# A change to a kernel

A Trainium2 kernel in raw Bass. Each change is traced through the code before it is run; then its result is given, and at the end why.

## The inputs

From the reference program:

~~~python
D_MODEL = 1024
BATCH = 1
SEQ = 256
DEPTH = 2
CTX_LEN = 256
GRID_W = 64
N_EVEN = (DEPTH + 1) // 2
N_ODD = DEPTH // 2
A_GROUPS = 4
A_GROUP_DIM = 128
A_WIDTH = A_GROUPS * A_GROUP_DIM
A_CHUNK = 128
B_HEADS = 4
B_HEAD_DIM = 128
B_WIDTH = B_HEADS * B_HEAD_DIM
B_CONV = 3
GDN_CHUNK = 64
AB_SPLITS = (A_WIDTH, 2 * A_WIDTH, 2 * A_WIDTH + 3 * B_WIDTH, 2 * A_WIDTH + 4 * B_WIDTH,
             2 * A_WIDTH + 4 * B_WIDTH + 2 * B_HEADS)
AB_IN = 2 * A_WIDTH + 4 * B_WIDTH + 4 * B_HEADS
AB_MIX = A_WIDTH + B_WIDTH
C_HEADS = 8
C_NOPE = 128
C_ROPE = 64
C_VDIM = 128
C_Q_LORA = 384
C_KV_LORA = 256
C_IN = C_Q_LORA + C_KV_LORA + C_ROPE
Q_BLOCK = 128
ROPE_THETA = 10000.0
D_FF = 2816
FFN_CONV = 3
EPS = 1e-6
DEPTH_2 = 1
HEAD_DIM = 64
MIX_WIDTH = D_MODEL
N_HEADS_A = (MIX_WIDTH // 2) // HEAD_DIM
N_HEADS_B = (MIX_WIDTH // 2) // HEAD_DIM
D_NOPE = HEAD_DIM
D_ROPE = HEAD_DIM // 2
KV_RANK = 2 * HEAD_DIM
V_DIM = HEAD_DIM
IDX_HEADS = 8
IDX_DIM = HEAD_DIM
TOPK_MAX = 256
def setup_inputs(seed=0):
    out = dict(first_inputs(seed))
    for name, value in second_inputs(seed + 1).items():
        if name != "x":
            out[name + "_2"] = value
    return out
def setup_inputs(seed=0):
    import zlib
    import numpy as np
    out = dict(_drawn_inputs(seed))
    spreads = {}
    factors = {'a_ln_g': 5.429,
     'a_ln_b': 7.828,
     'b_norm_g': 3.759,
     'mla_q_norm_g': 8.0,
     'mla_kv_norm_g': 4.925,
     'kv_norm_g_2': 8.0,
     'norm_cross_g_2': 8.0,
     'norm_mem_g_2': 8.0,
     'norm_mlp_g_2': 9.67,
     'norm_final_g_2': 7.434}
    for name, (base, spread) in spreads.items():
        noise = np.random.default_rng([zlib.crc32(name.encode()), seed]).standard_normal(out[name].shape)
        drawn = base * np.exp(spread * noise) if base else spread * noise
        out[name] = __import__('jax').numpy.asarray(drawn.astype(out[name].dtype))
    for name, factor in factors.items():
        out[name] = (out[name] * factor).astype(out[name].dtype)
    return out
~~~

## The kernel

This version passes the check below. Parts that the changes do not touch are left out, as marked.

~~~python
from contextlib import ExitStack
import concourse.bass as bass
from concourse import mybir
P = 128
D = 1024
KC = D // P
SEQ = 256
T2 = 2 * SEQ
D_FF = 2816
FC = D_FF // P
D_FF_2 = 4096
HEADS = 4
# ... lines 13 to 214 left out
def two_blocks_kernel(nc, x_in, mem_in, a_head, a_stream, w_stream, cols, gdn_tables, late_tables, ident, ws_t, bs_row, ln_rows, w_uk, w_uv, out):
# ... lines 216 to 219 left out
    with ctx:
# ... lines 221 to 378 left out
        def col(name, j=0):
            return C[:, COL_AT[name] + j:COL_AT[name] + j + 1]
        def gtab(name, j=0):
            return GTAB[:, GDN_AT[name] + j * P:GDN_AT[name] + (j + 1) * P]
        def ltab(name, j=0, w=SEQ):
            return LTAB[:, LATE_AT[name] + j * w:LATE_AT[name] + (j + 1) * w]
        def sem(name):
            return ctx.enter_context(nc.semaphore(name))
        cols_in, x_ready, gdn_in, ws_in, late_in, uk_in, mem_ready, out_done = map(
            sem, ("cols_in", "x_ready", "gdn_in", "ws_in", "late_in", "uk_in", "mem_ready", "out_done"))
        a_first = [sem(f"a_first{i}") for i in range(4)]
        w_landed = [sem(f"w_landed{i}") for i in range(4)]
        a_landed = [sem(f"a_landed{i}") for i in range(2)]
        w_high, w_low, pe_done, tile_out, a_used = map(sem, ("w_high_ready", "w_low_ready", "pe_done", "tile_out", "a_used"))
        cond_ready, mod_ready, init, m_sum, m_rows, m_done = map(
            sem, ("cond_ready", "mod_ready", "init", "m_sum", "m_rows", "m_done"))
        m_acc = [sem(f"m_acc_{engine}") for engine in ("gpsimd", "vector")]
        n_sq, n_early, n_ss, n_root, n_std, n_bc, n_xn, n_hi, n_lo = map(sem, ("n_sq", "n_early", "n_ss", "n_root", "n_std", "n_bc", "n_xn", "n_hi", "n_lo"))
        conv_mid, conv_done, silu_done, act_done, act_hi, act_lo = map(sem, ("conv_mid", "conv_done", "silu_done", "act_done", "act_hi", "act_lo"))
        dve_step, act_step = sem("dve_step"), sem("act_step")
        names = ("l2_sq l2_ss l2_root l2_std l2_bc l2_done g_rows g_in g_soft g_tr g_tok g_cs g_cum g_exp g_be gb_r gb_d gb_e gb_at gb_q gb_k "
                 "gv_t gv_vb gv_k lv_ct lv_m lv_m1 lv_x lv_tu uw_ready u_out w_out s_init on_sq on_ss on_root on_std on_bc on_n on_y on_hi y_b "
                 "vt_t vt_out ln_mean ln_sq ln_std ln_r ln_n ln_g ln_v sp_s sp_y sp_hi y_a").split()
        G = {n: sem(n) for n in names}
        sc_w, sc_v, sc_s, sc_state = ([sem(f"{n}{d}") for d in range(2)] for n in ("scan_w", "scan_v", "scan_s", "scan_state"))
        names = ("rp_m rp_d at_s at_m at_p at_n at_t at_pt at_o at_hi at_y ol_out ol_o ix_l ix_r ix_a am_ready we_t we_ready ct_t ct_out "
                 "ql_m ql_out").split()
        A = {n: sem(n) for n in names}
        class Layer:
            def __init__(self, name, heads, key_tiles, per_group, a0, e0, masked, scale):
                self.name, self.heads, self.kt, self.per, self.a0, self.e0 = name, heads, key_tiles, per_group, a0, e0
                self.n, self.masked, self.scale = 2 * heads, masked, scale
                self.groups = self.n // per_group
                self.banks = BK[0:2] if masked else [BK[0], BK[1], PL[0]]
                self.lag = per_group + (5 if name == "dsa" else 3)
                self.steps = self.n - per_group + self.lag + 1
        MLA = Layer("mla", 8, 4, 2, 0, 0, False, 192 ** -0.5)
        DSA = Layer("dsa", 8, 2, 4, 16, 8, True, 96 ** -0.5)
        DIL = Layer("dil", 8, 2, 4, 32, 12, True, 64 ** -0.5)
        CRS = Layer("cross", 4, 2, 2, 48, 16, False, 256 ** -0.5)
        LAT = slice(SEQ, T2)
        CTX = slice(0, SEQ)
        ROPE1 = [(MQ[:, 8 + i, :], T0["uq"] + 8 + i, "m") for i in range(4)] + [(KR[:, LAT], T0["in1"] + 5, "m")]
        ROPE2 = [(PJ[:, i, :], T0["in2"] + i, "32" if i in (4, 5, 7) else "64") for i in (10, 11, 12, 13, 8, 4, 5, 7, *range(14, 22))]
        SIDE = 16
        ROTATE_AT = {j: [r for r in (2 * j, 2 * j + 1) if r < len(ROPE2)] for j in range(SIDE)}
        INDEX_AT, TOP_AT, LATENT_AT = range(4, 8), range(8, 16), range(10, 14)
        def chunk_place(st, k, d):
            c = k if d == 0 else 3 - k
            return c, (c // 2) * 2 + d, 64 * (c % 2)
        def q_decayed(st, q):
            tl, d = q // 2, q % 2
            at = st * SEQ + tl * P
            return QG0[:, tl, :, :] if d == 0 else QKV[:, 0:HEADS, at:at + P]
        def squares(name, k):
            width = NORMS[NORM_I[name]][2]
            if name == "n1_1":
                return SQN[:, k, :]
            return TMP[:, k, :] if width == T2 else TMP[:, k, SEQ:T2]
        TURNS = [(3, 6), (13, 16)]
        LEVELS = [(lev, q) for lev in range(6) for q in range(4)]
        block = ctx.enter_context(nc.Block())
        @block.tensor
        def _(pe):
            mm = nc.tensor.matmul
            def mm3(out_, wh, wl, xh, xl, first, last):
                mm(out_, wh, xh, start=first, stop=False)
                mm(out_, wh, xl, start=False, stop=False)
                return mm(out_, wl, xh, start=False, stop=last)
            def weights(n, off=0):
                pe.wait_ge(w_low, n + 1 + off)
            def free_bank(t, off=0):
                pe.wait_ge(tile_out, t + 1 + off)
            def tile(n, t, x, width, off=0):
                weights(n, off)
                free_bank(t, off)
                for k in range(KC):
                    w = slice(k * P, (k + 1) * P)
                    last = mm3(PL[t % 2][:, 0:width], wh(n)[:, w], wl(n)[:, w], HH[:, k, x], HL[:, k, x], k == 0, k == KC - 1)
                last.then_inc(pe_done, 1)
# ... lines 459 to 470 stand in the diff
                            last = mm3(PL[(t + j) % 2][:, 0:width], wh(n + j)[:, w], wl(n + j)[:, w], HH[:, k, x], HL[:, k, x], k == 0, k == KC - 1)
                            if k == KC - 1:
                                last.then_inc(pe_done, 1)
            def mod_pair(h, acc, b, at, off=0):
                for s in range(2):
                    pe.wait_ge(m_acc[s], 1 - s + PAIR_OPS[s] * (h + 1 + off))
                for j in range(2):
                    for s in range(2):
                        c = 2 * (2 * h + j - at) + s + 4 * off
                        last = mm(BK[b][:, ds(c, 1)], acc[:, h % 2, s, j * P:(j + 1) * P], ONES[:, 0:1], start=True, stop=True)
                last.then_inc(m_done, 1)
            def norm_sum(name):
                _, nch, width = NORMS[NORM_I[name]]
                chunks = [0, *range(EARLY, nch)] if name in SUMMED else range(nch)
                for k in chunks:
                    if name in SUMMED and k == 0:
                        pe.wait_ge(n_early, (EARLY - 1) * (SUMMED.index(name) + 1))
                    else:
                        pe.wait_ge(n_sq, NORM_C0[name] + k + 1)
                    for t in range(width // P):
                        last = mm(SUMS[t][:, 0:1], squares(name, k)[:, t * P:(t + 1) * P], ONES[:, 0:1], start=(k == 0), stop=(k == nch - 1))
                last.then_inc(n_ss, 1)
            def norm_spread(name):
                pe.wait_ge(n_std, NORM_I[name] + 1)
                for t in range(NORMS[NORM_I[name]][2] // P):
                    last = mm(BK[0][:, t * P:(t + 1) * P], STD[:, 8 + t:9 + t].to_broadcast([P, P]), ID[:], start=True, stop=True)
                last.then_inc(n_bc, 1)
            def norm(name):
                norm_sum(name)
                norm_spread(name)
            pe.wait_ge(init, 1)
            pe.wait_ge(cond_ready, 1)
            for g in range(4):
                pe.wait_ge(a_first[g], 16)
                for k in range(KC):
                    at = COL_AT["cond"] + 2 * k
                    last = mm(MROWS[g][0:2, :], C[:, at:at + 2], A16[:, 4 * g + k // 2, k % 2 * 512:(k % 2 + 1) * 512], start=(k == 0), stop=(k == KC - 1))
                last.then_inc(m_sum, 1)
                if g == 0:
                    norm_sum("n1_0")
            pe.wait_ge(cols_in, 32)
            for m in range(A_FIRST):
                pe.wait_ge(m_rows, m // 4 + 1)
                nc.tensor.transpose(BK[1][:, 2 * m:2 * m + 2], MR[0:2, m // 4, m % 4 * P:(m % 4 + 1) * P], ID[0:2, 0:2]).then_inc(a_used, 1)
            norm_spread("n1_0")
            first_tiles("in0", "n1_0", slice(0, T2), T2)
            for s in (2, 3):
                tile(s, s, slice(0, T2), T2)
            mod_pair(0, ACC0, 5, 0)
            with pe.Fori(1, 5) as i:
                for s in range(4):
                    tile(s, s, slice(0, T2), T2, 4 * i)
                    if s % 2:
                        mod_pair((s - 3) // 2, ACC0, 5, 0, 2 * i)
            def lengths(j):
                pe.wait_ge(G["l2_sq"], j + 1)
                for t in range(4):
                    last = mm(BK[0][:, 8 * t + j:8 * t + j + 1], SQL[:, j % 4, t * P:(t + 1) * P], ONES[:, 0:1], start=True, stop=True)
                last.then_inc(G["l2_ss"], 1)
            for t in range(20, 24):
                tile(t, t, slice(0, T2), T2)
                if t % 2:
                    mod_pair((t - 3) // 2, ACC0, 5, 0)
                if t in (20, 22):
                    for j in range(2 * (t - 20), 2 * (t - 20) + 4):
                        lengths(j)
            tile(24, 24, slice(0, T2), T2)
            mod_pair(PAIRS_IN - 1, ACC0, 5, 0)
            pe.wait_ge(G["l2_std"], 1)
            for j in range(8):
                if j >= 4:
                    pe.wait_ge(G["l2_done"], j - 3)
                for t in range(4):
                    last = mm(BK[1 + j % 4][:, t * P:(t + 1) * P], L2[:, 1, 8 * t + j:8 * t + j + 1].to_broadcast([P, P]), ID[:], start=True, stop=True)
                last.then_inc(G["l2_bc"], 1)
            pe.wait_ge(G["g_soft"], 1)
            for t in range(4):
                last = nc.tensor.transpose(BK[0][:, 40 * t:40 * t + 40], GT[0:40, t * P:(t + 1) * P], ID[0:40, 0:40])
            last.then_inc(G["g_tr"], 1)
            pe.wait_ge(G["g_tok"], 1)
# ... lines 551 to 729 left out
            def down(layer, ah, al, width):
                name = f"dn{layer}"
                def one(m, i, per, first):
                    t = T0[name] + m
                    free_bank(t, per * i)
                    for k in range(FC):
                        n, w = B0[name] + 3 * m + k // 8, slice(k % 8 * P, (k % 8 + 1) * P)
                        if k % 8 == 0:
                            weights(n, 3 * per * i)
# ... lines 739 to 774 left out
            def chunks(name, per, xh, xl, ready):
                done = -1
                for m in range(dict((s, n) for s, _, n in STAGES)[name]):
                    t = T0[name] + m
                    free_bank(t)
                    for k in range(per):
                        n, w = B0[name] + (m * per + k) // 8, slice((m * per + k) % 8 * P, ((m * per + k) % 8 + 1) * P)
                        if n != done:
                            weights(n)
# ... lines 784 to 788 left out
            def moving(name, xh, xl, x0, some, toks, per_tile):
                for b in some:
                    n = B0[name] + b
                    weights(n)
                    first, final = b % per_tile == 0, b % per_tile == per_tile - 1
                    for tok in range(toks):
                        t = T0[name] + (b // per_tile) * toks + tok
                        if first:
                            free_bank(t)
# ... lines 798 to 951 left out
            def down2(i):
                for m in range(2):
                    t = T0["dn2"] + m
                    free_bank(t, 2 * i)
                    for k in range(32):
                        n, w = B0["dn2"] + 4 * m + k // 8, slice(k % 8 * P, (k % 8 + 1) * P)
                        if k % 8 == 0:
                            weights(n, 8 * i)
# ... lines 960 to 1131 left out
        def norm_dst(name, k, low):
            if name in NORM_OUT:
                return NORM_OUT[name][low][:, k, :]
            x = CTX if name == "mem" else LAT if NORMS[NORM_I[name]][2] == SEQ else slice(0, T2)
            return (HL if low else HH)[:, k, x]
# ... lines 1137 to 1139 left out
        def _(act):
            f = nc.scalar.activation
            steps = [0]
            def link(ins):
                steps[0] += 1
                ins.then_inc(act_step, 1)
                act.wait_ge(act_step, steps[0])
            def split(n, off=0):
                if n >= NBLK:
                    return
                act.wait_ge(w_landed[n % 4], 16 * (n // 4 + 1) + 4 * off)
                if n >= 2:
                    act.wait_ge(pe_done, DONE_BLOCK[slot_before(n)] + off)
                f(wh(n), RAW[:, n % 4, :], ACT.Copy).then_inc(w_high, 1)
            def done(t, off=0):
                act.wait_ge(pe_done, DONE_TILE[t] + off)
            def norm_start(name):
                i = NORM_I[name]
                f(SM[:, 32 + i:33 + i], col("one"), ACT.Sqrt)
                if NORM_S0[name]:
                    act.wait_ge(n_lo, NORM_S0[name])
                if i:
                    act.wait_ge(n_xn, NORM_C0[name])
            def square(name, k, ready):
                act.wait_ge(*ready)
                f(squares(name, k), norm_src(name, k), ACT.Square).then_inc(n_sq, 1)
            def norm_root(name):
                i = NORM_I[name]
                width = NORMS[i][2]
                features = {"cq": 384, "ckv": 256, "kv2": 128}.get(name, D)
                act.wait_ge(n_ss, i + 1)
                for t in range(width // P):
                    last = f(STD[:, t:t + 1], SUMS[t][:, 0:1], ACT.Sqrt, scale=1.0 / features, bias=col("eps"))
                last.then_inc(n_root, 1)
            def norm_high(name, some=None):
                _, nch, width = NORMS[NORM_I[name]]
                if name not in SPLIT:
                    return
                for k in some or range(nch):
                    act.wait_ge(n_xn, NORM_C0[name] + k + 1)
                    if name in MODULATED:
                        layer, part = MODULATED[name]
                        act.wait_ge(mod_ready, {"n1_0": 1, "n2_0": 2}.get(name, 3))
                        for x, s in streams(name):
                            last = f(norm_dst(name, k, 0)[:, x], TMP[:, k, x], ACT.Identity, bias=MOD[:, layer, part, k, s:s + 1])
                        last.then_inc(n_hi, 1)
                    else:
                        f(norm_dst(name, k, 0), TMP[:, k, 0:width], ACT.Copy).then_inc(n_hi, 1)
            def norm_end(name):
                norm_root(name)
                norm_high(name)
            def norm(name, ready):
                norm_start(name)
                for k in range(NORMS[NORM_I[name]][1]):
                    square(name, k, ready(k))
                norm_end(name)
            def residuals(name, per, then):
                norm_start(then)
                for m in range(KC):
                    if m:
                        square(then, m - 1, (tile_out, T0[name] + m + 2))
                    for k in range(per):
                        split(B0[name] + per * m + k + lead(name))
                square(then, KC - 1, (tile_out, T0[name] + KC + 2))
                norm_end(then)
            def conv_in(t, k, cv, taps, width, it=0, per=0):
                act.wait_ge(pe_done, DONE_TILE[t] + per * it)
                act.wait_ge(conv_done, cv + k + 1 + per * it)
                n = width // SEQ
                f(XP[:, k % 2, 0:n, 1:SEQ + 1], PL[t % 2][:, 0:width].rearrange("p (s t) -> p s t", s=n), ACT.Copy)
                f(C1[:, k % 2, 0:width], PL[t % 2][:, 0:width], ACT.Identity, scale=C[:, ds(taps + 3 * k + 1 + 3 * per * it, 1)]).then_inc(tile_out, 1)
            act.dma_start(C[:], cols).then_inc(cols_in, 16)
            act.dma_start(ID[:], ident).then_inc(cols_in, 16)
            act.wait_ge(cols_in, 32)
            cond = C[:, COL_AT["cond"]:COL_AT["cond"] + 16]
            f(cond, cond, ACT.Silu).then_inc(cond_ready, 1)
            norm_start("n1_0")
            for k in range(KC):
                square("n1_0", k, (x_ready, 16))
            norm_root("n1_0")
            for g in range(4):
                act.wait_ge(m_sum, g + 1)
                f(MR[0:2, g, :], MROWS[g][0:2, :], ACT.Copy).then_inc(m_rows, 1)
# ... lines 1223 to 1230 stand in the diff
                    done(s, 4 * i)
                    f(UVF[:, ds(s * T2 + 4 * T2 * i, T2)], PL[s % 2][:], ACT.Gelu).then_inc(tile_out, 1)
            with act.Fori(0, 3) as i:
                for s in range(4):
                    split(8 + s + 2, 4 * i)
                    conv_in(8 + s, s, 0, COL_AT["bconv"], T2, i, 4)
                    act.wait_ge(conv_done, s + 3 + 4 * i)
                    f(QKVF[:, ds(s * T2 + 4 * T2 * i, T2)], C1[:, s % 2, :], ACT.Silu).then_inc(silu_done, 1)
            act.wait_ge(silu_done, 12)
            for t in range(20, 24):
                split(t + 2)
                if t in (20, 22):
                    for j in range(2 * (t - 20), 2 * (t - 20) + 4):
                        if j >= 4:
                            act.wait_ge(G["l2_ss"], j - 3)
                        f(SQL[:, j % 4, :], QKV[:, j, :], ACT.Square).then_inc(G["l2_sq"], 1)
                done(t)
                f(GATE[:, t - 20, :], PL[t % 2][:], ACT.Silu).then_inc(tile_out, 1)
            act.wait_ge(G["l2_ss"], 8)
            f(L2[:, 0, :], BK[0][:, 0:32], ACT.Sqrt, bias=col("eps")).then_inc(G["l2_root"], 1)
            split(26)
            done(24)
            act.wait_ge(G["g_rows"], 1)
            f(GA[0:8, :], PL[0][0:8, :], ACT.Identity, bias=C[0:8, COL_AT["dt_bias"]:COL_AT["dt_bias"] + 1])
            link(f(GT[32:40, :], PL[0][32:40, :], ACT.Sigmoid))
            f(SM[:, 2:3], col("one"), ACT.Copy).then_inc(tile_out, 1)
            link(f(GB[0:8, :], GA[0:8, :], ACT.Abs))
            link(f(GB[0:8, :], GB[0:8, :], ACT.Exp, scale=-1.0))
            f(SM[0:8, 4:5], C[0:8, COL_AT["a_log"]:COL_AT["a_log"] + 1], ACT.Exp)
            f(GB[0:8, :], GB[0:8, :], ACT.Ln, bias=C[0:8, COL_AT["one"]:COL_AT["one"] + 1]).then_inc(G["g_in"], 1)
            def values(st, k):
                for tl, at in enumerate(TURNS[st]):
                    if k - at in (1, 2):
                        y, d = 2 * st + tl, k - at - 1
                        act.wait_ge(G["gv_t"], y + 1)
                        for h in range(HEADS):
                            last = f(VB[:, 2 * tl + d, h, :], PL[0][:, h * P:(h + 1) * P], ACT.Identity, scale=GTOK[:, y, 32 + 4 * d + h:33 + 4 * d + h])
                        last.then_inc(G["gv_vb"], 1)
            def spatial_gate(k):
                if k in (10, 12):
                    for t in (k - 10, k - 9):
                        act.wait_ge(G["vt_t"], t + 1)
                        f(UV[:, 4:8, t * P:(t + 1) * P], PL[t % 2][:].rearrange("p (a b) -> p a b", a=4), ACT.Copy, accum_out=SM[:, 50 + t:51 + t]).then_inc(G["vt_out"], 1)
                if k in (14, 15):
                    act.wait_ge(G["ln_mean"], 1)
                    for t in (2 * k - 28, 2 * k - 27):
                        if t:
                            act.wait_ge(G["ln_sq"], t)
                        f(STD[:].rearrange("p (a b) -> p a b", a=4), UV[:, 4:8, t * P:(t + 1) * P], ACT.Square, bias=SM[:, 54 + t:55 + t], accum_out=SM[:, 58 + t:59 + t]).then_inc(G["ln_sq"], 1)
                if k == 16:
                    act.wait_ge(G["ln_sq"], 4)
                    f(SM[:, 58:62], SM[:, 58:62], ACT.Sqrt, scale=1.0 / 512, bias=col("eps")).then_inc(G["ln_std"], 1)
            def out_squares(st):
                f(ONQ[:], QKV[:, 8:12, st * SEQ:(st + 1) * SEQ], ACT.Square).then_inc(G["on_sq"], 1)
            def out_root(st):
                act.wait_ge(G["on_ss"], st + 1)
                f(SM[:, 64:72], PL[0][:, 0:8], ACT.Sqrt, scale=1.0 / P, bias=col("eps")).then_inc(G["on_root"], 1)
            def first_outputs(k):
                if k == 4:
                    out_squares(0)
                if k == 7:
                    out_root(0)
            act.wait_ge(G["g_cum"], 1)
            f(EG[:], GC[:, :, :, 0:4], ACT.Exp).then_inc(G["g_exp"], 1)
            act.wait_ge(G["g_cum"], 2)
            f(EK[:], EK[:], ACT.Exp).then_inc(G["g_exp"], 1)
            for st in range(2):
                for q in range(4):
                    z = 4 * st + q
                    act.wait_ge(G["gb_r"], z + 1)
                    if z >= 2:
                        act.wait_ge(G["gb_at"], z - 1)
                        act.wait_ge(G["gb_q"], z - 1)
                    f(ER[:, z % 2, :, :], ROWS[q % 2][0][:].rearrange("p (a b) -> p a b", a=HEADS), ACT.Exp).then_inc(G["gb_e"], 1)
                    act.wait_ge(G["gb_d"], z + 1)
                    f(DT[:, z % 2, :, :], DT[:, z % 2, :, :], ACT.Exp).then_inc(G["gb_e"], 1)
                for k in range(4, 24):
                    act.wait_ge(G["lv_m"], 24 * st + k + 1)
                    if k >= 6:
                        act.wait_ge(G["lv_x"], 20 * st + k - 5)
# ... lines 1311 to 1327 left out
            def up(layer, ah, width):
# ... lines 1329 to 1331 left out
                def more(s, i):
                    split(B0[name] + s + lead(name), 4 * i)
# ... lines 1334 to 1362 left out
            def project(name, evac, loops=2):
                with act.Fori(0, loops) as i:
                    for s in range(4):
                        split(B0[name] + s + lead(name), 4 * i)
# ... lines 1367 to 1374 left out
            split(B0["in1"] + 2)
            for m, o in enumerate([CQ[:, 0, :], CQ[:, 1, :], CQ[:, 2, :], CKV[:, 0, :], CKV[:, 1, :], KR[:]]):
                split(B0["in1"] + m + lead("in1"))
# ... lines 1378 to 1381 left out
            def walk(name, place_of, beside=None):
                nb, nt = next((b, t) for s, b, t in STAGES if s == name)
                events = [(DONE_BLOCK[B0[name] + b], 0, b) for b in range(nb)] + [(DONE_TILE[T0[name] + t], 1, t) for t in range(nt)]
                for _, is_tile, j in sorted(events):
# ... lines 1386 to 1391 left out
                    else:
                        split(B0[name] + j + lead(name))
# ... lines 1394 to 1439 left out
            for m in (20, 21):
                split(B0["in2"] + m + lead("in2"))
# ... lines 1442 to 1445 left out
            for j in range(SIDE):
                if j < 8:
                    split(B0["xk"] + j + lead("xk"))
                    done(T0["xk"] + j)
                    f(KCR[:, j, :], PL[(T0["xk"] + j) % 2][:, 0:SEQ], ACT.Copy).then_inc(tile_out, 1)
                else:
                    split(B0["xv"] + j - 8 + lead("xv"))
# ... lines 1453 to 1477 left out
            with act.Fori(0, 8) as i:
                for s in range(4):
                    split(B0["up2"] + s + lead("up2"), 4 * i)
# ... lines 1481 to 1487 left out
        @block.vector
        def _(dve):
            v = nc.vector
            steps = [0]
            def link(ins):
                steps[0] += 1
                ins.then_inc(dve_step, 1)
                dve.wait_ge(dve_step, steps[0])
            def low(n, off=0):
                if n >= NBLK:
                    return
                dve.wait_ge(w_high, n + 1 + off)
                v.tensor_tensor(wl(n), RAW[:, n % 4, :], wh(n), ALU.subtract).then_inc(w_low, 1)
            def modulation(b, first, n, at=0):
                bias = C[:, COL_AT["ada_b"] + first:COL_AT["ada_b"] + first + n].unsqueeze(2).to_broadcast([P, n, 2])
                o = MODF[:, 2 * first:2 * (first + n)].rearrange("p (m s) -> p m s", s=2)
                return v.tensor_tensor(o, BK[b][:, 2 * at:2 * (at + n)].rearrange("p (m s) -> p m s", s=2), bias, ALU.add)
            def gains(layer, which):
                at = COL_AT["norm1" if which == 0 else "norm2"] + KC * layer
                g = C[:, at:at + KC].unsqueeze(2).to_broadcast([P, KC, 2])
                return v.scalar_tensor_tensor(GM[:, layer, which, :, :], MOD[:, layer, 3 * which + 1, :, :], 1.0, g, ALU.add, ALU.mult)
            def norm_factor(name):
                i = NORM_I[name]
                nt = NORMS[i][2] // P
                dve.wait_ge(n_root, i + 1)
                v.reciprocal(STD[:, 8:8 + nt], STD[:, 0:nt]).then_inc(n_std, 1)
            def norm(name):
                i = NORM_I[name]
                _, nch, width = NORMS[i]
                if name != "n1_0":
                    norm_factor(name)
                dve.wait_ge(n_bc, i + 1)
                layer, part = MODULATED.get(name, (0, 0))
                def low_part(k):
                    dve.wait_ge(n_hi, NORM_S0[name] + k + 1)
                    if name in MODULATED:
                        for x, s in streams(name):
                            last = v.scalar_tensor_tensor(norm_dst(name, k, 1)[:, x], TMP[:, k, x], MOD[:, layer, part, k, s:s + 1], norm_dst(name, k, 0)[:, x],
                                                          ALU.add, ALU.subtract)
                    else:
                        last = v.tensor_tensor(norm_dst(name, k, 1), TMP[:, k, 0:width], norm_dst(name, k, 0), ALU.subtract)
                    last.then_inc(n_lo, 1)
                for k in range(nch):
                    src = norm_src(name, k)
                    o = TMP[:, k, 0:width] if name in SPLIT else src
                    if name in MODULATED:
                        for x, s in streams(name):
                            ins = v.scalar_tensor_tensor(o[:, x], src[:, x], GM[:, layer, part // 3, k, s:s + 1], BK[0][:, x], ALU.mult, ALU.mult)
                    else:
                        gain = {"cq": "mla_q", "ckv": "mla_kv"}.get(name, name)
                        ins = v.scalar_tensor_tensor(o, src, col(gain, k), BK[0][:, 0:width], ALU.mult, ALU.mult)
                    ins.then_inc(n_xn, 1)
                    if name in SPLIT and k:
                        low_part(k - 1)
                if name in SPLIT:
                    low_part(nch - 1)
            def conv(t, k, cv, taps, width, it=0, per=0):
                n = width // SEQ
                o = C1[:, k % 2, 0:width].rearrange("p (s t) -> p s t", s=n)
                dve.wait_ge(tile_out, t + 3 + per * it)
                v.scalar_tensor_tensor(o, XP[:, k % 2, 0:n, 0:SEQ], C[:, ds(taps + 3 * k + 3 * per * it, 1)], o, ALU.mult, ALU.add).then_inc(conv_mid, 1)
                dve.wait_ge(conv_mid, cv + k + 1 + per * it)
                v.scalar_tensor_tensor(o, XP[:, k % 2, 0:n, 2:SEQ + 2], C[:, ds(taps + 3 * k + 2 + 3 * per * it, 1)], o, ALU.mult, ALU.add).then_inc(conv_done, 1)
            def add(name, m, gate, width, it=0, per=0):
                t = T0[name] + m
                blocks = DONE_TILE[T0[name] + 1] - DONE_TILE[T0[name]]
                dve.wait_ge(pe_done, DONE_TILE[t] + blocks * per * it)
                for x, s in ([(CTX, 0), (LAT, 1)] if width == T2 else [(LAT, 1)]):
                    o = XF[:, ds(m * T2 + x.start + per * T2 * it, SEQ)]
                    y = PL[t % 2][:, x if width == T2 else CTX]
                    if gate is None:
                        last = v.tensor_tensor(o, o, y, ALU.add)
                    else:
                        g = MODF[:, ds((gate * KC + m) * 2 + s + 2 * per * it, 1)]
                        last = v.scalar_tensor_tensor(o, y, g, o, ALU.mult, ALU.add)
                last.then_inc(tile_out, 1)
            norm_factor("n1_0")
            dve.wait_ge(cond_ready, 1)
            dve.wait_ge(a_used, A_FIRST)
            link(modulation(1, 0, A_FIRST))
# ... lines 1568 to 1575 stand in the diff
                    dve.wait_ge(m_done, h + 1 + off)
                dve.wait_ge(a_landed[half], 16 * (h + 1) + 16 * off)
                o = acc[:, h % 2, 1, :]
                for k in range(4):
                    n = 4 * half + k
                    if k == 3:
                        dve.wait_ge(m_acc[0], PAIR_OPS[0] * h + (2, 5)[half] + PAIR_OPS[0] * off)
                    w, at = AR[:, half, k * 256:(k + 1) * 256], COL_AT["cond"] + 2 * n + 1
                    if n == 0:
                        ins = v.tensor_scalar(o, w, C[:, at:at + 1], None, ALU.mult)
                    else:
                        dve.wait_ge(m_acc[1], KC * h + n + KC * off)
                        ins = v.scalar_tensor_tensor(o, w, C[:, at:at + 1], o, ALU.mult, ALU.add)
                    ins.then_inc(m_acc[1], 1)
            with dve.Fori(0, 2) as i:
                for s in range(4):
                    low(s + 2, 4 * i)
                    mod_half(s, ACC0, 2 * i)
            with dve.Fori(0, 3) as i:
                for s in range(4):
                    low(8 + s + 2, 4 * i)
                    conv(8 + s, s, 0, COL_AT["bconv"], T2, i, 4)
                    mod_half(8 + s, ACC0, 2 * i)
            for t in range(20, 25):
                low(t + 2)
                if t < 2 * PAIRS_IN:
                    mod_half(t, ACC0)
            dve.wait_ge(G["l2_root"], 1)
            v.reciprocal(L2[:, 1, :], L2[:, 0, :]).then_inc(G["l2_std"], 1)
            dve.wait_ge(m_done, 2 + PAIRS_IN)
            link(modulation(5, A_FIRST, 2 * PAIRS_IN))
            gains(0, 1).then_inc(mod_ready, 1)
            v.memset(GT[:], 0.0).then_inc(G["g_rows"], 1)
            for j in range(8):
                dve.wait_ge(G["l2_bc"], j + 1)
                factor = BK[1 + j % 4][:]
                if j < 4:
                    ins = v.scalar_tensor_tensor(QKV[:, j, :], QKV[:, j, :], P ** -0.5, factor, ALU.mult, ALU.mult)
                else:
                    ins = v.tensor_tensor(QKV[:, j, :], QKV[:, j, :], factor, ALU.mult)
                ins.then_inc(G["l2_done"], 1)
            dve.wait_ge(G["g_in"], 1)
            link(v.scalar_tensor_tensor(GA[0:8, :], GA[0:8, :], 0.0, GB[0:8, :], ALU.max, ALU.add))
            v.tensor_scalar(GT[0:8, :], GA[0:8, :], SM[0:8, 4:5], -1.0, ALU.mult, ALU.mult).then_inc(G["g_soft"], 1)
            dve.wait_ge(G["g_tr"], 1)
            v.tensor_copy(GTOK[:], BK[0][:, 0:160].rearrange("p (t r) -> p t r", t=4)).then_inc(G["g_tok"], 1)
            dve.wait_ge(G["g_cs"], 1)
            v.tensor_copy(GC[:], BK[5][:, 0:64].rearrange("p (t d r) -> p t d r", t=4, d=2)).then_inc(G["g_cum"], 1)
            dve.wait_ge(G["g_cum"], 1)
            v.tensor_tensor(EK[:], GC[:, :, :, 4:8], GC[:, :, :, 0:4], ALU.subtract).then_inc(G["g_cum"], 1)
            dve.wait_ge(G["g_exp"], 1)
            link(v.tensor_tensor(BE[:], EG[:], GTOK[:, :, 32:40].rearrange("p t (d h) -> p t d h", d=2), ALU.mult))
            dve.wait_ge(G["g_exp"], 2)
            dve.wait_ge(gdn_in, 16)
            def keys(st, k):
                for tl, at in enumerate(TURNS[st]):
                    if k - at in (1, 2):
                        y = 2 * st + tl
                        dve.wait_ge(G["gv_t"], y + 1)
                        for d in range(2):
                            o, factor = ((KBG, BE), (KD, EK))[k - at - 1]
                            last = v.tensor_tensor(o[:, 2 * tl + d, :, :], PL[1][:].rearrange("p (a b) -> p a b", a=HEADS),
                                                   factor[:, y, d, :].unsqueeze(2).to_broadcast([P, HEADS, P]), ALU.mult)
                        last.then_inc(G["gv_k"], 1)
            def spatial_gate(k):
                if k == 13:
                    dve.wait_ge(G["vt_out"], 4)
                    v.tensor_scalar(SM[:, 54:58], SM[:, 50:54], -1.0 / 512, None, ALU.mult).then_inc(G["ln_mean"], 1)
                if k == 17:
                    dve.wait_ge(G["ln_std"], 1)
                    v.reciprocal(SM[:, 58:62], SM[:, 58:62]).then_inc(G["ln_r"], 1)
                    dve.wait_ge(G["ln_r"], 1)
                    dve.wait_ge(ws_in, 48)
                if 18 <= k < 22:
                    t = k - 18
                    x = UV[:, 4:8, t * P:(t + 1) * P]
                    v.tensor_scalar(x, x, SM[:, 54 + t:55 + t], SM[:, 58 + t:59 + t], ALU.add, ALU.mult).then_inc(G["ln_n"], 1)
                    dve.wait_ge(G["ln_n"], t + 1)
                    v.tensor_tensor(x, x, LNR[:, 0, :, :], ALU.mult).then_inc(G["ln_g"], 1)
                if k >= 24:
# ... lines 1656 to 1752 left out
            def project(name, width=None, gate=None, loops=2):
                with dve.Fori(0, loops) as i:
                    for s in range(4):
                        if width:
                            add(name, s, gate, width, i, 4)
                        low(B0[name] + s + lead(name), 4 * i)
            def up(layer, ah, al, width):
# ... lines 1760 to 1762 left out
                def more(s, i):
                    low(B0[name] + s + lead(name), 4 * i)
# ... lines 1765 to 1799 left out
            def down(layer, width):
                name = f"dn{layer}"
                if layer == 0:
                    for m in range(KC):
# ... lines 1804 to 1808 left out
                        low(B0[name] + 3 * m + lead(name))
                        low(B0[name] + 3 * m + 1 + lead(name))
                        add(name, m, 5, width)
                        low(B0[name] + 3 * m + 2 + lead(name))
# ... lines 1813 to 1816 left out
                with dve.Fori(0, 2) as i:
                    for m in range(4):
                        for k in range(3):
                            low(B0[name] + 3 * m + k + lead(name), 12 * i)
                        add(name, m, 11, width, i, 4)
            def rest(name):
                for b in range(next(n for s, n, _ in STAGES if s == name)):
                    low(B0[name] + b + lead(name))
# ... lines 1825 to 1832 left out
            low(B0["in1"] + 2)
# ... lines 1834 to 1883 left out
            low(B0["in2"] + 20 + lead("in2"))
            low(B0["in2"] + 21 + lead("in2"))
# ... lines 1886 to 1888 left out
            for j in range(SIDE):
                low((B0["xk"] + j if j < 8 else B0["xv"] + j - 8) + lead("xk"))
# ... lines 1891 to 1925 left out
            with dve.Fori(0, 8) as i:
                for s in range(4):
                    low(B0["up2"] + s + lead("up2"), 4 * i)
# ... lines 1929 to 1935 left out
            with dve.Fori(0, 3) as i:
                for m in range(2):
                    for k in range(4):
                        low(B0["dn2"] + 4 * m + k + lead("dn2"), 8 * i)
                    add("dn2", m, None, SEQ, i, 2)
            for m in (6, 7):
                for k in range(4):
                    low(B0["dn2"] + 4 * m + k + lead("dn2"))
# ... lines 1944 to 1957 left out
~~~

## The check

Each version is built for the chip and then run in the instruction-level simulator with its race detector on. The run must end, and the outputs must be finite and agree with the reference within bounds. A version can fail by a data race, a semaphore race, a deadlock, NaN or inf, wrong values, a read of memory that it has not written, or a refusal by the build. The simulator fills memory that was never written with NaN and refuses most reads of bytes that still belong to an earlier tile.

## Change 1, to the kernel above

~~~diff
--- before.py
+++ after.py
@@ -459,12 +459,12 @@
             def first_tiles(name, norm_name, x, width):
                 n, t = B0[name], T0[name]
                 behind = 3 if lead(name) == 2 else 1
-                for j in range(2):
-                    weights(n + j)
-                    free_bank(t + j)
                 for step in range(KC + behind):
                     for j, k in ((0, step), (1, step - behind)):
                         if 0 <= k < KC:
+                            if k == 0:
+                                weights(n + j)
+                                free_bank(t + j)
                             if j == 0:
                                 pe.wait_ge(n_lo, NORM_S0[norm_name] + k + 1)
                             w = slice(k * P, (k + 1) * P)
@@ -1223,8 +1223,8 @@
             for j in range(2):
                 f(SM[:, j:j + 1], col("one"), ACT.Copy).then_inc(tile_out, 1)
             split(0)
+            split(1)
             norm_high("n1_0")
-            split(1)
             with act.Fori(0, 2) as i:
                 for s in range(4):
                     split(s + 2, 4 * i)
@@ -1568,8 +1568,8 @@
             gains(0, 0).then_inc(mod_ready, 1)
             dve.wait_ge(mod_ready, 1)
             low(0)
+            low(1)
             norm("n1_0")
-            low(1)
             def mod_half(j, acc, off=0):
                 h, half = j // 2, j % 2
                 if half == 0:
~~~

### Trace

1. The hunks, in order.
 - `first_tiles` (PE): `weights(n + j)` and `free_bank(t + j)` move from a loop at the top to just before each tile's k = 0 matmul. Touches waits on `w_low` and `tile_out`, banks PL[t % 2].
 - ACT: `split(1)` moves ahead of `norm_high("n1_0")`. Touches RAW slot 1, wh(1), `w_high`.
 - DVE: `low(1)` moves ahead of `norm("n1_0")`. Touches RAW slot 1, wh(1), wl(1), `w_low`.

2. PE trips for "in0". The ACT loop splits `s + 2` beside tile s, which points to a lead of 2, so behind = 3.
 - Step 0: j = 0, k = 0 waits `w_low >= 1`, `tile_out >= 1`, `n_lo >= 1` (taking NORM_S0 of the first norm as 0), then writes PL[0].
 - Step 3: j = 0 runs k = 3 with `n_lo >= 4`. Then j = 1, k = 0 waits `w_low >= 2`, `tile_out >= 2`, and writes PL[1].
 - Step 7: j = 0 ends with k = 7 after `n_lo >= 8`. Step 10: j = 1 ends.
 Every j still meets its k = 0 before its other k, so no matmul precedes its own weight wait. With behind = 1 the second tile merely starts at step 1. `pe_done` keeps its order.

3. Can PE read unfinished activations now that `w_low >= 2` no longer follows the whole norm? It used to, because `low(1)` came after `norm`. Now tile 0 overlaps the norm. HL chunk k is signalled by `last.then_inc(n_lo, 1)`, and `low_part` first waits `n_hi` at k + 1, so HH chunk k is covered too. `pe.wait_ge(n_lo, NORM_S0[norm_name] + k + 1)` precedes each j = 0 matmul; j = 1 reads the same chunk later on the same queue. Closed.

4. Does tile 0 write PL[0] before its earlier users finish? The two startup `tile_out` increments follow `norm_root` and all four MR copies on ACT. `w_low >= 1` further implies `low(0)`, which waits for `split(0)`, issued after both increments. The Trainium skill calls the ScalarE queue strict FIFO. Reads of SUMS and MROWS are therefore behind PE, whichever banks they name.

5. Is there a bank conflict in the new overlap? DVE's norm reads BK[0] while PE writes PL[0] and PL[1]. BK is indexed to 5 and PL by parity, fitting eight separate banks, though the allocation itself is left out. The collision rule in the Trainium skill's PSUM page is per bank and quadrant, so distinct banks suffice. The BK[1] read by `modulation(1, 0, A_FIRST)` is ended by `link` before `low(0)`. The two accumulation groups are in PL[0] and PL[1], so neither start clears the other's bits.

6. Can the moved conversions deadlock? ACT `split(1)` waits only `w_landed[1] >= 16`, since `n >= 2` is false. DVE `low(1)` waits `w_high >= 2`, which that split supplies without needing the norm. ACT then enters `norm_high`, and DVE enters `norm`, supplying `n_xn`. PE issues `norm_spread("n1_0")` before `first_tiles`, so `n_bc` does not depend on weights. No cycle. The issuing of the block 1 DMA is left out; the printed lines show no dependence of it on the norm.

7. Are wh(1) and wl(1) live under another name at the earlier time? The m_sum waits before `split(1)` finish the A16 reads; `n_ss` finishes the SQN reads. MR's transposes may still run during the split, and only an unseen alias would matter there. DVE waits `a_used` before either low. The allocation lines are left out, so nothing more is claimed.

8. Who loses an order formerly carried by the late `w_low = 2`?
 - RAW slot 1 may be reloaded sooner, but `low(1)` waits `w_high >= 2`, so both reads of RAW are finished when it signals.
 - A later BK[0] write, such as `lengths`, follows `n_lo >= 8` on PE, and each `n_lo` comes from a DVE instruction after the corresponding BK[0] read.
 - The first Gelu follows `done(0)`, whose last matmul waited `n_lo >= 8`.
 The semaphores keep single producers here: ACT for `w_high`, DVE for `w_low` and `n_lo`. Each count is monotonic, so no foreign increment can satisfy a wait.

9. Other callers of `first_tiles` get the same relaxation. Tile t writes only its own bank, guarded by `free_bank(t)`, and reads only block n, guarded by `weights(n)`. Tile t + 1 keeps both its waits. Later waits cannot stall a producer that earlier ones did not.

10. Forecast: no fault found. The riskiest new access is PE reading HH and HL while the norm is still producing later chunks; the per-chunk `n_lo` wait closes it. Remaining doubt lies in unseen aliases and DMA issue order. The version should pass.

Verdict before the run: it passes the check (chance of passing: 94 in 100).

### Result

The version passed the check.

## Why change 1 passed

A near version deadlocked:

~~~text
DeadlockException: Deadlock detected!
simulate(): machine quiescent with 41 timeline(s) still parked — deadlock:
  core 0 I-13477: parked on SemWait { wait: SyncWait { sync_type: semaphore, id: 130, ant_name: Some("m_acc_vector"), wait_mode: sem_ge_reg, wait_value: None, wait_reg: Some("SP_tmp_6660") }, receive_overhead_ns: 0 }
  core 0 I-268: parked on SemWait { wait: SyncWait { sync_type: semaphore, id: 139, ant_name: Some("n_lo"), wait_mode: sem_ge_imm, wait_value: Some(1), wait_reg: None }, receive_overhead_ns: 29 }
[cut]
~~~

From that version to this one:

~~~diff
--- before.py
+++ after.py
@@ -1224,6 +1224,6 @@
                 f(SM[:, j:j + 1], col("one"), ACT.Copy).then_inc(tile_out, 1)
             split(0)
+            split(1)
             norm_high("n1_0")
-            split(1)
             with act.Fori(0, 2) as i:
                 for s in range(4):
~~~

The order between ACT and DVE could most easily have broken. DVE now runs `low(1)` before `norm("n1_0")`. That `low(1)` waits `dve.wait_ge(w_high, n + 1 + off)`, here 2, and the second `w_high` increment comes from `split(1)` on ACT. On ACT, `norm_high` waits `act.wait_ge(n_xn, NORM_C0[name] + k + 1)`, which only DVE's `norm` supplies.

In the near version `split(1)` stood after `norm_high("n1_0")`. ACT waited for `n_xn` from a norm that DVE had not begun, and DVE waited for `w_high` from a split that ACT had not reached. The message shows the consequence: a wait for `n_lo` at 1, likely PE's first activation wait in `first_tiles`. The wait on `m_acc_vector` is likely further downstream. The ACT and DVE waits are not in the printed part of the message.

With `split(1)` ahead of `norm_high`, its only wait is `w_landed[1]` at 16, so DVE gets `w_high` 2 and goes on to `norm`. The deciding rule comes from the code: a wait placed ahead of its own producer's precondition on two in-order queues closes a cycle. PE remains safe through its `n_lo` wait for each chunk.

The trace in hindsight. The forecast was right, and step 6 decided it: it found that `split(1)` needs nothing from the norm and supplies `low(1)`.

Step 7 is false in "`n_ss` finishes the SQN reads". For `n1_0`, `squares` returns `TMP`; `SQN` is returned only for `n1_1`, so that wait ends the TMP reads.

Step 5's bank separation was a guess from index ranges, and step 7's aliases and step 8's RAW reload rested on left-out lines. The pass shows no simulated fault from those in this run; it does not settle the chip.

To carry over. When a conversion on one engine is moved ahead of a phase that two engines share, check that its producer on the other engine also stands ahead of that engine's waits for the phase.
